# A change to a kernel

A Trainium2 kernel in raw Bass. Each change is traced through the code before it is run; then its result is given, and at the end why.

## The inputs

From the reference program:

~~~python
D_MODEL = 2048
BATCH = 1
SEQ = 256
DEPTH = 1
GRID_W = 64
CTX_LEN = 256
D_SSM = 1024
GROUP_CH = 16
SSM_GROUPS = D_SSM // GROUP_CH
SSM_STATE = 64
N_DIR = 2
DT_MIN = 1e-3
DT_MAX = 1e-1
N_HEADS = 8
HEAD_DIM = 64
V_DIM = 2 * HEAD_DIM
D_QK = N_HEADS * 2 * HEAD_DIM
D_ATTN = N_HEADS * V_DIM
ATTN_SCALE = HEAD_DIM ** -0.5
ROPE_AXIS_DIM = HEAD_DIM // 2
ROPE_BASE = 10000.0
Q_BLOCK = 128
D_FF = ((8 * D_MODEL + 3 * 256 - 1) // (3 * 256)) * 256
D_IN = D_SSM + 2 * D_QK + D_ATTN + 2 * D_MODEL
IN_SPLITS = (D_SSM, D_SSM + D_QK, D_SSM + 2 * D_QK, D_SSM + 2 * D_QK + D_ATTN,
             D_SSM + 2 * D_QK + D_ATTN + D_MODEL)
EPS = 1e-6
kernel_name = "hybrid_s5_diffattn_dit_block"
~~~

The reference program's inputs, by name, type and shape:

~~~text
x: float32 [1, 256, 2048]
c: float32 [1, 2048]
ctx: float32 [1, 256, 2048]
c_ctx: float32 [2048]
w_ada: float32 [1, 2048, 12288]
b_ada: float32 [1, 12288]
norm1_g: float32 [1, 2048]
w_in: float32 [1, 2048, 8192]
ssm_a_re: float32 [1, 2, 64, 64]
ssm_a_im: float32 [1, 2, 64, 64]
ssm_log_dt: float32 [1, 2, 64]
ssm_b_re: float32 [1, 2, 64, 64, 16]
ssm_b_im: float32 [1, 2, 64, 64, 16]
ssm_c_re: float32 [1, 2, 64, 16, 64]
ssm_c_im: float32 [1, 2, 64, 16, 64]
ssm_d: float32 [1, 1024]
w_glu: float32 [1, 1024, 1024]
b_glu: float32 [1, 1024]
lambda_q1: float32 [1, 64]
lambda_k1: float32 [1, 64]
lambda_q2: float32 [1, 64]
lambda_k2: float32 [1, 64]
subln_g: float32 [1, 128]
w_proj_ssm: float32 [1, 1024, 2048]
w_proj_attn: float32 [1, 1024, 2048]
w_out: float32 [1, 2048, 2048]
norm2_g: float32 [1, 2048]
w_ffn_in: float32 [1, 2048, 11264]
w_ffn_out: float32 [1, 5632, 2048]
norm_f_g: float32 [2048]
~~~

## The kernel

This version passes the check below. Parts that the changes do not touch are left out, as marked.

~~~python
from contextlib import ExitStack, contextmanager
import numpy as np
import concourse.bass as bass
from concourse import mybir
ALU = mybir.AluOpType
ACT = mybir.ActivationFunctionType
F32 = mybir.dt.float32
F32R = mybir.dt.float32r
I32 = mybir.dt.int32
AX_X = mybir.AxisListType.X
ds = bass.ds
P = 128
D = 2048
KT = D // P
L = 256
TT = L // P
NB = 512
SSM, G, GC, NS = 1024, 64, 16, 64
CH = 8
NCH = L // CH
H, HD = 8, 64
SCALE = HD ** -0.5
# ... lines 23 to 25 left out
EPS = 1e-6
LAM_INIT = 0.8 - 0.6
NQ = G // 4
# ... lines 29 to 33 left out
class Tally:
    def __init__(self, sem, start=0):
        self.sem, self.base, self.i, self.per, self.n = sem, start, None, 0, 0
    def tick(self, ins):
        self.n += 1
        return ins.then_inc(self.sem, 1)
# ... lines 40 to 42 left out
    def wait(self, eng):
        eng.wait_ge(self.sem, self.value())
@contextmanager
def repeat(eng, lo, hi, per):
    with eng.Fori(lo, hi) as i:
        for t, n in per.items():
            t.base += t.n - lo * n
            t.n, t.i, t.per = 0, i, n
        yield i
        for t, n in per.items():
            assert t.n == n, (t.sem, t.n, n)
    for t, n in per.items():
        t.base += hi * n
        t.n, t.i = 0, None
def layer_program(nc, a, out):
    ctx = ExitStack()
    with ctx:
        def small(name, shape, dt=F32):
            return ctx.enter_context(nc.sbuf_tensor(name, shape, dt))
        def sem(name):
            return ctx.enter_context(nc.semaphore(name))
        ident = small("ident", [P, P])
        ones = small("ones", [P, P])
# ... lines 66 to 71 left out
        modraw = small("modraw", [P, 64])
        modc = small("modc", [P, 64])
        gain2 = small("gain2", [P, KT])
        lam_t = small("lam_t", [P, 3, G])
# ... lines 76 to 84 left out
        oss = small("oss", [P, 2 * H])
        gsub = small("gsub", [P, 1])
        arena = (nc.sbuf_base + 31) // 32 * 32
        top = 202
        def at(name, kib, shape, dt=F32):
            size = int(np.prod(shape[1:])) * 4
            assert kib * KB + size <= top * KB, (name, kib, size)
            return nc.alloc_sbuf_tensor_at(name, shape, dt, offset=arena + int(kib * KB))
# ... lines 93 to 97 left out
        xin = at("xin", 96, [P, 4, D])
        xT = at("xT", 128, [P, KT, 2 * L])
# ... lines 100 to 111 left out
        ustate = at("ustate", 96, [P, 2 * NCH, 2, G])
# ... lines 113 to 126 left out
        qT = at("qT", 192, [P, H, L])
        qh = at("qh", 164, [P, 2, L])
        o_all = at("o_all", 192, [P, H, 2, P])
# ... lines 130 to 136 stand in the diff
        strip_r = at("strip_r", 104, [P, 2, 4, 15, GC])
        rmat = at("rmat", 182, [P, 2, 2, 4, CH, GC])
        rtmp = [at("rtmp0", 190, [P, NB]), at("rtmp1", 168, [P, NB])]
        strip = at("strip", 144, [GC, 2, 4, 15 * GC])
        toep = at("toep", 152, [P, 2, 4, P])
# ... lines 142 to 147 stand in the diff
        uquad = at("uquad", 165, [P, 2, 4, NCH])
        z = at("z", 192, [P, 8, L])
        zs = at("zs", 96, [P, 2, 8, L], F32R)
# ... lines 151 to 168 left out
        acc2 = at("acc2", 200, [P, NB])
# ... lines 170 to 176 left out
        ps = ctx.enter_context(nc.psum_tensor("ps", [P, 8, NB], F32))
# ... lines 178 to 186 left out
        ada2_used = sem("ada2_used")
# ... lines 188 to 190 left out
        ada_cols = sem("ada_cols")
        mod_out = sem("mod_out")
# ... lines 193 to 196 left out
        xT_mm, xT_out = sem("xT_transposed"), [sem("xT_copied0"), sem("xT_copied1")]
# ... lines 198 to 202 left out
        g_built, g_mm, g_out, e_mm, e_out = (sem(n) for n in ("g_built", "g_mm", "g_out", "e_mm", "e_out"))
        scanned = sem("scanned")
        q_out, q_rot, q_mm, qT_out = (sem(n) for n in ("q_out", "q_rot", "q_mm", "qT_out"))
        qh_in = sem("qh_in")
        s_mm, s_nm, s_exp, s_pd, t_mm, pT_out, o_mm, o_out = (
            sem(n) for n in ("scores", "neg_max_done", "probs", "pdiff_done", "p_transposed", "pT_out", "o_mm", "o_out"))
# ... lines 209 to 216 stand in the diff
        diag_done, row_mm, row_out = sem("diag_done"), sem("row_mm"), sem("row_out")
        gate_sig, ms_done, m_done, mt_mm, mt_hi, mt_lo = (
            sem(n) for n in ("gate_sig", "ms_done", "m_done", "mt_mm", "mt_hi", "mt_lo"))
# ... lines 220 to 225 left out
        dve_seq, act_seq, pool_seq = sem("dve_seq"), sem("act_seq"), sem("pool_seq")
# ... lines 227 to 230 left out
        wo_v, fi_v, fo_v = tiles(a["w_out"][0]), tiles(a["w_ffn_in"][0]), tiles(a["w_ffn_out"][0])
        WU, WQ, WK, WV, WGS, WGA = 0, 2, 4, 6, 8, 12
        M_KV, M_Q, M_GATE, M_GY, M_GLU, M_MERGE, M_WO, M_FI = 16, 48, 64, 96, 128, 136, 168, 200
# ... lines 234 to 239 stand in the diff
            cs = [cT[:, c, ds(q * 4, 4), :].unsqueeze(2).broadcast_to(shape) for c in range(2)]
            return powers, cs, buffer[:].rearrange("p (g s c) -> p g s c", g=4, s=CH)
        block = ctx.enter_context(nc.Block())
        @block.sync
        def _(sp):
# ... lines 245 to 334 left out
            sp.dma_start(normf[:], a["norm_f_g"].unsqueeze(0).broadcast_to([P, D])).then_inc(s_normf, 16)
# ... lines 336 to 339 left out
            sp.wait_ge(s_out, 16 * TT)
        @block.tensor
        def _(pe):
            mm = nc.tensor.matmul
            misc = Tally(pe_misc)
            def tr(dst, src, k):
                return nc.tensor.transpose(dst, src, ident[0:k, 0:k])
# ... lines 347 to 352 left out
            def parameters():
                pe.wait_ge(s_params, 16 * 6)
                tr(ps[:, 7, 0:G], par_in[0:G, 0], G)
                misc.tick(tr(ps[:, 7, G:2 * G], par_in[0:G, 1], G))
            def ada_blocks(i, s_list=(0, 1), between=None):
# ... lines 358 to 364 stand in the diff
                            ins = mm(ps[0:2, s, :], silu_c[:, 2 * g + k], raw[:, g % 4, k], start=(g + k == 0),
                                     stop=(g == 7 and k == 1))
                            if k:
                                ins.then_inc(ada_used, 1)
            pe.wait_ge(act_misc, 1)
            ada_blocks(0, (0,), parameters)
# ... lines 371 to 385 stand in the diff
            def item(m, slot, body):
                pe.wait_ge(lo_done, m + 1)
                for k in range(2):
                    ins = body(k, wring[:, slot])
                return ins.then_inc(mm_done, 1)
            def tokens(banks, lhs, start, stop, tls, free=None):
                def f(k, w):
                    for n, t in enumerate(tls):
                        if free and start and k == 0:
                            pe.wait_ge(*free(n))
                        hi, lo = lhs(0, k, t), lhs(1, k, t)
                        mm(ps[:, banks + n, :], hi, w[:, 0, k], start=start and k == 0, stop=False)
                        mm(ps[:, banks + n, :], hi, w[:, 1, k], start=False, stop=False)
                        ins = mm(ps[:, banks + n, :], lo, w[:, 0, k], start=False, stop=stop and k == 1)
                    return ins
                return f
# ... lines 402 to 413 left out
            def ada_reduce(b):
                pe.wait_ge(ada2_used, b * 16 + 16)
# ... lines 416 to 418 left out
                ins.then_inc(ada_cols, 1)
# ... lines 420 to 429 left out
            with pe.Fori(0, 2) as i:
                for it in range(8):
# ... lines 432 to 438 left out
                    else:
                        pe.wait_ge(uv_out, i * 4 + (it // 2 + 1))
                        pe.wait_ge(*((e_out, i * 8 + 1) if it == 1 else (u_out, i * 4 + it // 2)))
# ... lines 442 to 445 left out
                for it in range(8):
# ... lines 447 to 462 left out
                    pe.wait_ge(e_out, i * 8 + (it + 1))
# ... lines 464 to 478 left out
            def q_transposes(n):
                pe.wait_ge(q_rot, n + 1)
                for t in range(2):
                    for hh in range(4):
                        ins = tr(ps[:, 4 + t, hh * P:(hh + 1) * P], qraw[:, t, hh * P:(hh + 1) * P], P)
# ... lines 484 to 495 stand in the diff
                    ins = mm(ps[:, 2 * qt + mp, :], qh[:, mp, qt * P:(qt + 1) * P],
                             kT[:, ds(hd, 1), :].squeeze(1), start=True, stop=True)
                ins.then_inc(s_mm, 1)
            def values(hd, qt, un):
                pe.wait_ge(s_pd, un + 1)
                if not (isinstance(un, int) and un == 0):
                    pe.wait_ge(pT_out, un)
# ... lines 503 to 505 left out
                pe.wait_ge(pT_out, un + 1)
                if not (isinstance(un, int) and un == 0):
                    pe.wait_ge(o_out, un)
                for t in range(4):
# ... lines 510 to 521 stand in the diff
            def att(n, hh, first, last):
                hd = n * 2 + hh
# ... lines 524 to 539 stand in the diff
                att(n, 0, False, False)
                att(n, 1, False, False)
# ... lines 542 to 559 stand in the diff
                    for c in range(2):
                        ins = mm(ps[0:GC, 6 + g // 2, (g % 2) * 240:(g % 2) * 240 + 240],
                                 bquad[:, s, c, g],
                                 strip_r[:, c, g].rearrange("p b c -> p (b c)"), start=c == 0, stop=c == 1)
                ins.then_inc(st_mm, 1)
            def outputs(q, i, s):
                pe.wait_ge(s_toep[s], i * 128 + 128)
                pe.wait_ge(hq_done, q + 1)
                for g in range(4):
                    dst = ps[0:NCH, 4 + s, g * P:(g + 1) * P]
                    mm(dst, uquad[:, s, g], toep[:, s, g, :], start=True, stop=False)
                    for c in range(2):
                        ins = mm(dst, hq[:, s, c, g, :], rmat[:, s, c, g].rearrange("p t c -> p (t c)"),
                                 start=False, stop=c == 1)
                ins.then_inc(y_mm, 1)
            def y_turn(i):
                pe.wait_ge(yj_out, i * 2 + 2)
# ... lines 577 to 611 stand in the diff
                ins.then_inc(row_mm, 1)
            pe.wait_ge(yj_out, 16)
            for n in range(4):
                rows(diag[:, 4 * n:4 * n + 4, :].rearrange("p j n -> p (j n)"), 4, n, 1)
            pe.wait_ge(zs_lo, 1)
            pe.wait_ge(z_out, 8)
# ... lines 618 to 717 left out
        def _(act):
            af = nc.scalar.activation
            seq = Tally(act_seq)
# ... lines 721 to 727 left out
            for t in range(4):
                src = a["ctx"] if t < TT else a["x"]
                act.dma_start(xin[:, t], src[0, (t % TT) * P:(t % TT + 1) * P, :]).then_inc(s_x, 16)
            act.wait_ge(main_free, 2)
            af(silu_c[:], vcol1[:, 25:57].rearrange("p (s k) -> p k s", s=2), ACT.Silu).then_inc(act_misc, 1)
            for n, name in enumerate(("ssm_a_re", "ssm_a_im")):
                for d in range(2):
                    act.dma_start(par_in[0:G, n, d * NS:(d + 1) * NS], a[name][0, d]).then_inc(s_params, 16)
            for d in range(2):
                act.dma_start(par[d * NS:(d + 1) * NS, 0],
                              a["ssm_log_dt"][0, d:d + 1].broadcast_to([NS, G])).then_inc(s_params, 16)
            for n, name in enumerate(("lambda_q1", "lambda_k1", "lambda_q2", "lambda_k2")):
                act.dma_start(lam_in[:, n], a[name][0:1].broadcast_to([P, HD])).then_inc(s_lams, 16)
# ... lines 741 to 747 left out
            for t in range(4):
# ... lines 749 to 751 left out
                af(square[:], xin[:, t], ACT.Square, accum_out=ss[:, t:t + 1]).then_inc(s_ssq, 1)
# ... lines 753 to 758 left out
            def ada_row(s, n):
                act.wait_ge(ada_used, n * 8 + 8)
                af(mod_row[0:2, ds(n * NB, NB)], ps[0:2, s, :], ACT.Copy).then_inc(main_free, 1)
            def ada_rows(i):
                for s in range(2):
# ... lines 764 to 772 stand in the diff
                for st in range(2):
                    part = xT[:, k, st * L:(st + 1) * L]
                    af(part, part, ACT.Identity, bias=mod1[:, k, 1 - st:2 - st], scale=gain1[:, k, 1 - st:2 - st]
                       ).then_inc(h_ready, 1)
                act.wait_ge(h_ready, 2 * k + 2)
                af(hT[:, :, 0, k, :], xT[:, k, :].rearrange("p (s n) -> p s n", s=2), ACT.Copy).then_inc(h_hi, 1)
            LAND = 256
            def hi(slot, rslot, landed, free):
# ... lines 781 to 783 left out
                af(wring[:, slot, 0], raw[:, rslot], ACT.Copy).then_inc(hi_done, 1)
# ... lines 785 to 789 left out
            def mod_copy(b):
                act.wait_ge(ada_cols, b + 2)
                af(modraw[:, ds(b * 8, 8)], ps[:, 4, 0:8], ACT.Copy).then_inc(mod_out, 1)
# ... lines 793 to 796 left out
            for b in range(2):
# ... lines 798 to 803 left out
                for c in range(4):
                    af(uT[:, 4 * b + c], ps[:, c, :], ACT.Copy).then_inc(main_free, 1)
# ... lines 806 to 860 left out
            def probs(qt, un):
                act.wait_ge(s_nm, un + 1)
                for mp in range(2):
                    ins = af(prob[:, qt, mp], ps[:, 2 * qt + mp, :], ACT.Exp, bias=neg_max[:, qt, mp:mp + 1],
                             scale=SCALE, accum_out=row_sum[:, qt, mp:mp + 1])
                ins.then_inc(s_exp, 1)
            def p_out(qt, un):
                act.wait_ge(t_mm, un + 1)
                af(pT[:, qt], ps[:, 4, :].rearrange("p (t n) -> p t n", t=4), ACT.Copy).then_inc(pT_out, 1)
            def gate_out(n, bank, stages):
                act.wait_ge(mm_done, n * 8 + (M_GATE + 8))
                for t in range(TT):
# ... lines 873 to 877 left out
                    af(stage[:], ps[:, bank + t, :], ACT.Sigmoid).then_inc(gate_sig, 1)
                    act.wait_ge(gate_sig, n * 2 + (t + 1))
# ... lines 880 to 905 left out
            att(H // 2 - 1, 0, True)
            att(H // 2 - 1, 1, True)
# ... lines 908 to 917 stand in the diff
                   ps[0:GC, 6:8, 0:480].rearrange("p b (g n) -> p b g n", g=2), ACT.Copy).then_inc(st_out, 1)
            def yj_copy(s, q, i, first):
                act.wait_ge(y_mm, q + 1)
                if not first:
                    act.wait_ge(yT_mm, i)
                af(yj[:, :, s * 64:(s + 1) * 64].rearrange("p t (g c) -> p g t c", g=4),
                   ps[0:NCH, 4 + s, :].rearrange("p (g t c) -> p g t c", g=4, t=CH), ACT.Copy).then_inc(yj_out, 1)
            def gelu(i, ct):
                act.wait_ge(yT_mm, i)
                af(z[:, ds(ct, 1), :].rearrange("p o (j t) -> p (o j) t", t=CH),
                   ps[:, 0, 0:L].rearrange("p (t j) -> p j t", t=CH), ACT.Gelu_apprx_tanh).then_inc(z_out, 1)
            def spread_strip(s, q):
                act.wait_ge(st_done, q + 1)
# ... lines 931 to 941 stand in the diff
                    if k + 2 < 8:
                        hi_y(u, k + 2)
                    elif not last_unit:
# ... lines 945 to 950 left out
                yj_copy(s, q, i, isinstance(u, int) and i == 0)
                ahead(2 * j + 1)
            def y_unit(u, first, last):
# ... lines 954 to 968 stand in the diff
                act.wait_ge(row_mm, n + 1)
                af(g1row[:, n * NB:(n + 1) * NB], ps[:, 4 + n, :], ACT.Copy).then_inc(row_out, 1)
            for b in range(2):
# ... lines 972 to 981 left out
                af(ys[:, 0, 4 * b:4 * b + 4], y32[:], ACT.Copy).then_inc(ys_hi, 1)
# ... lines 983 to 998 left out
            for n in range(4):
                act.wait_ge(row_mm, 5 + n)
                af(g2row[:, n * NB:(n + 1) * NB], ps[:, 4 + n, :], ACT.Copy).then_inc(row_out, 1)
# ... lines 1002 to 1008 left out
            for n in range(4):
                act.wait_ge(h32_done, 4 * n + 4)
                af(h2T[:, 0, 4 * n:4 * n + 4], h32[:, 4 * n:4 * n + 4], ACT.Copy).then_inc(h2_hi, 1)
# ... lines 1012 to 1044 left out
        def _(dve):
            V = nc.vector
            seq = Tally(dve_seq)
            def link(ins):
                seq.tick(ins)
                seq.wait(dve)
                return ins
            tt, ts, stt, cp = V.tensor_tensor, V.tensor_scalar, V.scalar_tensor_tensor, V.tensor_copy
# ... lines 1053 to 1147 left out
            for c in range(2):
                cp(tab[0:NS, c], pw[0:NS, 0:CH, c, :].rearrange("p i g -> p g i")[:, :, ::-1])
                ins = cp(tab[NS:, c], pw[NS:, 0:CH, c, :].rearrange("p i g -> p g i"))
            ins.then_inc(tab_done, 1)
            dve.wait_ge(act_misc, 2)
# ... lines 1153 to 1161 stand in the diff
            for n in range(2):
                dve.wait_ge(xT_out[n], KT // 2)
            stt(gain1[:], mod1[:, KT:2 * KT, :], 1.0, vcol[:, 96:112].unsqueeze(2).broadcast_to([P, KT, 2]),
                ALU.add, ALU.mult).then_inc(gains, 1)
            LAND = 256
            def lo(m, slot, rslot):
                dve.wait_ge(hi_done, m + 1)
                tt(wring[:, slot, 1], raw[:, rslot], wring[:, slot, 0].bitcast(F32), ALU.subtract).then_inc(lo_done, 1)
            def ada_sum(b, t):
# ... lines 1171 to 1173 left out
                for k in range(2):
                    col = silu_c[:, 2 * (t % 8) + k, 0:1]
                    if t % 8 == 0 and k == 0:
                        dve.wait_ge(ada_cols, b + 1)
                        link(ts(dst, raw[:, pos % 4, 0], col, None, ALU.mult))
                        continue
                    if k == 0:
                        dve.wait_ge(ada2_used, b * 16 + t)
                    ins = stt(dst, raw[:, pos % 4, k], col, dst, ALU.mult, ALU.add)
                    if k:
                        ins.then_inc(ada2_used, 1)
# ... lines 1185 to 1218 left out
            with repeat(dve, 0, 2, {seq: 32 + 7 + 16}) as i:
# ... lines 1220 to 1227 left out
                for it in range(8):
# ... lines 1229 to 1236 left out
                    gsl = ds(i * 32 + 4 * it, 4)
# ... lines 1238 to 1267 left out
            def combine(qt, un):
# ... lines 1269 to 1273 left out
                stt(first_map, prob[:, qt, 1], row_inv[:, qt, 1:2], first_map, ALU.mult, ALU.add).then_inc(s_pd, 1)
            def head_out(qt, hd, un):
                dve.wait_ge(o_mm, un + 1)
                ts(o_all[:, ds(hd, 1), qt, :].squeeze(1), ps[:, 5, qt * P:(qt + 1) * P], 1.0, None, ALU.mult
                   ).then_inc(o_out, 1)
# ... lines 1279 to 1299 left out
            def queries(hd):
                seq.tick(cp(qh[0:HD, 0], qT[0:HD, ds(hd, 1), :].squeeze(1)))
                cp(qh[HD:, 1], qT[HD:, ds(hd, 1), :].squeeze(1)).then_inc(qh_in, 1)
# ... lines 1303 to 1311 left out
            att(H // 2 - 1, 0, False, True)
            att(H // 2 - 1, 1, False, True)
# ... lines 1314 to 1336 stand in the diff
                if not first:
                    dve.wait_ge(st_mm, q)
                r = rmat[:, s].rearrange("p c g t e -> p (c g) (t e)")
                st = strip_r[:].rearrange("p c g b e -> p (c g) (b e)")
                seq.tick(cp(bquad[:, s], bbar[:, :, ds(q * 4, 4), :]))
                seq.tick(cp(st[0:NS, :, 7 * GC:], r[0:NS]))
                cp(st[NS:, :, 0:8 * GC], r[NS:]).then_inc(sr_done, 1)
            def skip_in(s, q):
                dve.wait_ge(st_out, q + 1)
                link(tt(dblk[:], ident[0:GC, 0:GC].unsqueeze(1).broadcast_to([GC, 4, GC]),
# ... lines 1347 to 1369 stand in the diff
                T, C, tmp = r_parts(s, q, rtmp[1])
                o = rmat[:, s, 1, :, ::-1]
                seq.tick(tt(o, C[1], T[0], ALU.mult))
                link(tt(tmp, C[0], T[1], ALU.mult))
                link(tt(o, o, tmp, ALU.subtract))
            def g2_sum(u, t):
                pos = 2 * t + 1
                dve.wait_ge(raw_landed[pos % 4], u * 64 + (LAND + 16 * ((R_GY + pos) // 4 + 1)))
                for k in range(2):
                    col = silu_c[:, 2 * t + k, 0:1]
                    if t == 0 and k == 0:
                        dve.wait_ge(ada_cols, u + 7)
                        link(ts(acc2[:], raw[:, pos % 4, 0], col, None, ALU.mult))
                        continue
                    if k == 0:
                        dve.wait_ge(ada2_used, u * 8 + (96 + t))
                    ins = stt(acc2[:], raw[:, pos % 4, k], col, acc2[:], ALU.mult, ALU.add)
                    if k:
                        ins.then_inc(ada2_used, 1)
                    else:
                        link(ins)
            def y_quad(u, j, last, before_last, last_unit):
# ... lines 1392 to 1412 stand in the diff
                    y_quad(u, j, last and j == 3, last and j >= 2, last)
# ... lines 1414 to 1426 stand in the diff
            link(tt(modc[:, 48:64], modraw[:, 48:64], vcol[:, 80:96], ALU.add))
            def diagonals(dst, first, n):
                return tt(dst, ident[:].unsqueeze(1).broadcast_to([P, n, P]),
                          modc[:, first:first + n].unsqueeze(2).broadcast_to([P, n, P]), ALU.mult)
            dve.wait_ge(y_mm, NQ)
            diagonals(diag[:], 0, 16).then_inc(diag_done, 1)
            dve.wait_ge(zs_hi, 1)
            tt(zs[:, 1], z[:], zs[:, 0].bitcast(F32), ALU.subtract).then_inc(zs_lo, 1)
# ... lines 1435 to 1446 left out
            def turn_lo(n, b):
                dve.wait_ge(mt_hi, n)
                tt(mT[:, 1, ds(b * 4, 4), :], ps[:, 0:2, :].rearrange("p a (c n) -> p (a c) n", c=2),
                   mT[:, 0, ds(b * 4, 4), :].bitcast(F32), ALU.subtract).then_inc(mt_lo, 1)
            def merge(b, first):
                for it in range(8):
# ... lines 1453 to 1455 left out
                    if it == 4:
                        dve.wait_ge(s_gates, b * 32 + 32)
                        dve.wait_ge(mm_done, b * 8 + (M_MERGE + 4))
                        tt(m_ssm[:], ps[:, 4:6, :], gates[:, ds(b, 1), 0].squeeze(1), ALU.mult).then_inc(ms_done, 1)
# ... lines 1460 to 1462 left out
                tt(merged[:], merged[:], m_ssm[:], ALU.add).then_inc(m_done, 1)
# ... lines 1464 to 1544 left out
            for t in range(TT):
                stt(fin[:, t], x[:, t], rstd[:, t:t + 1], normf[:], ALU.mult, ALU.mult).then_inc(f_done, 1)
        @block.gpsimd
        def _(pool):
            pt = nc.gpsimd.tensor_tensor
            seq = Tally(pool_seq)
            def link(ins):
                seq.tick(ins)
                seq.wait(pool)
            def products(out_a, out_b, a1, b1, a2, b2, op_a, a3, b3, a4, b4, op_b, tmps, done):
                for n, (o, p0, p1, p2, p3, op) in enumerate(((out_a, a1, b1, a2, b2, op_a), (out_b, a3, b3, a4, b4, op_b))):
# ... lines 1556 to 1558 left out
                    if n:
                        pt(o, o, tmp, op).then_inc(done, 1)
# ... lines 1561 to 1563 left out
            def g_build(i, s, free):
                if free is not None:
                    pool.wait_ge(g_mm, free)
                gsl = ds(i * 8 + 4 * s, 4)
# ... lines 1568 to 1580 left out
            pool.wait_ge(e_out, NQ + 1)
            with repeat(pool, 1, 2 * NCH, {seq: 4}) as k:
                h = ustate[:, ds(k - 1, 1), :, :].squeeze(1)
                seq.tick(pt(scan_t[:, 0], h, lam8_t[:, 0].unsqueeze(1).broadcast_to([P, 2, G]), ALU.mult))
                link(pt(scan_t[:, 1, ::-1], h, lam8_t[:, 1:3][:, ::-1], ALU.mult))
                link(pt(scan_t[:, 0], scan_t[:, 0], scan_t[:, 1], ALU.add))
                hk = ustate[:, ds(k, 1), :, :].squeeze(1)
                link(pt(hk, hk, scan_t[:, 0], ALU.add))
# ... lines 1589 to 1595 stand in the diff
                T, C, tmp = r_parts(s, q, rtmp[0])
                o = rmat[:, s, 0, :, ::-1]
# ... lines 1598 to 1609 stand in the diff
        "w_ffn_out", "norm_f_g"]
def _rope_table():
# ... lines 1612 to 1635 left out
~~~

## The check

Each version is built for the chip and then run in the instruction-level simulator with its race detector on. The run must end, and the outputs must be finite and agree with the reference within bounds. A version can fail by a data race, a semaphore race, a deadlock, NaN or inf, wrong values, a read of memory that it has not written, or a refusal by the build. The simulator fills memory that was never written with NaN and refuses most reads of bytes that still belong to an earlier tile. The race detector takes semaphore waits and drains, with what follows from them, as order. Queue order serves between TensorE's matmuls and transposes, except in the row-tile case below; on another engine it does not order a compute instruction's write after an earlier compute instruction's read, whatever the distance. It also counts as data races, when nothing orders them, two engines on one PSUM bank and 32-partition quadrant, reads included; two matmuls from different row tiles of one tiling mode into one bank and quadrant; and two Pool instructions in which different Q7 cores both read or both write the same 16 partitions, the cores being counted from each operand's start partition. A wait on an engine's compute instruction covers its earlier compute instructions. Most reads of SBUF or PSUM bytes last written under another tensor's name are refused, padding included.

## Change 1, to the kernel above

~~~diff
--- before.py
+++ after.py
@@ -130,7 +130,7 @@
         prob = at("prob", 182, [P, 2, 2, NB])
         pT = at("pT", 160, [P, 2, 4, P])
         gate_st = [at("gate_st0", 166, [P, NB]), at("gate_st1", 168, [P, NB])]
-        osq = at("osq", 182, [P, 2 * H, P])
+        osq = at("osq", 152, [P, 2 * H, P])
         oT = at("oT", 48, [P, 2, H, L], F32R)
         c_in = at("c_in", 144, [P, 2, 8, P])
         cT = at("cT", 96, [P, 2, G, GC])
@@ -142,6 +142,7 @@
         hq = at("hq", 156, [P, 2, 2, 4, NCH])
         hq_raw = at("hq_raw", 158, [P, 2, 4, NCH])
         hq_t = at("hq_t", 159, [P, 2, 4, NCH])
+        lamq = at("lamq", 151.75, [P, 3, 4])
         yj = at("yj", 160, [NCH, CH, P])
         dblk = at("dblk", 151.5, [GC, 4, GC])
         bquad = at("bquad", 164, [P, 2, 2, 4, GC])
@@ -209,8 +210,8 @@
         o_norm, oT_mm, oT_hi, oT_lo = (sem(n) for n in ("o_norm", "oT_mm", "oT_hi", "oT_lo"))
         o_ss, o_root = sem("o_ss"), sem("o_root")
         c_mm, c_out = sem("c_mm"), sem("c_out")
-        r_built, sr_done, st_mm, st_out, st_done, hq_done, y_mm, yj_out, yT_mm, z_out = (
-            sem(n) for n in ("r_built", "strip_r_done", "strip_mm", "strip_copied", "strip_done", "hq_done", "y_mm",
+        r_built, hraw_in, sr_done, st_mm, st_out, st_done, hq_done, y_mm, yj_out, yT_mm, z_out = (
+            sem(n) for n in ("r_built", "hraw_in", "strip_r_done", "strip_mm", "strip_copied", "strip_done", "hq_done", "y_mm",
                              "yj_out", "yT_mm", "z_out"))
         zs_hi, zs_lo, glu_sig, glu_y, ys_hi, ys_lo = (
             sem(n) for n in ("zs_hi", "zs_lo", "glu_sig", "glu_y", "ys_hi", "ys_lo"))
@@ -234,6 +235,7 @@
         M_FO = M_FI + 16 * FB
         R_SHIFT1, R_SHIFT2 = 96, 128
         R_GY = M_GY + R_SHIFT1
+        o_bank = (0, 1, 4, 5)
         def r_parts(s, q, buffer):
             shape = [P, 4, CH, GC]
             powers = [tab[:, c, ds(q * 4, 4), :].unsqueeze(3).broadcast_to(shape) for c in range(2)]
@@ -358,7 +360,7 @@
                 for s in s_list:
                     pe.wait_ge(main_free, i * 2 + (s + 1))
                     for g in range(8):
-                        if between and g == 2:
+                        if between and g == 5:
                             between()
                         pe.wait_ge(raw_landed[g % 4], i * 64 + (32 * s + 16 * (g // 4) + 16))
                         for k in range(2):
@@ -371,15 +373,17 @@
             ada_blocks(0, (1,))
             ada_blocks(1)
             pe.wait_ge(x2_done, 4)
+            pe.wait_ge(e_out, 1)
             for k in range(KT):
-                if k >= 2:
-                    pe.wait_ge(xT_out[k % 2], k // 2)
+                if k >= 4:
+                    pe.wait_ge(xT_out[k % 2], k // 2 - 1)
                 for t in range(4):
-                    ins = tr(ps[:, 4 + k % 2, t * P:(t + 1) * P], xin[:, t, k * P:(k + 1) * P], P)
+                    ins = tr(ps[:, 4 + k % 4, t * P:(t + 1) * P], xin[:, t, k * P:(k + 1) * P], P)
                 ins.then_inc(xT_mm, 1)
             with pe.Fori(2, 4) as i:
                 ada_blocks(i)
             pe.wait_ge(main_free, 10)
+            pe.wait_ge(xT_out[0], KT // 2)
             for j in range(2 * KT):
                 ins = tr(ps[:, 6, 2 * j:2 * j + 2], mod_row[0:2, j * P:(j + 1) * P], 2)
             ins.then_inc(ada_cols, 1)
@@ -484,12 +488,19 @@
                 ins.then_inc(q_mm, 1)
             def h_lat(it):
                 return lambda hl, k, t: hT[:, 1, hl, 2 * it + k, t * P:(t + 1) * P]
+            def gate_item(n, k, bank, first):
+                if k == 0 and not first:
+                    pe.wait_ge(gate_sig, n * 2)
+                item(n * 8 + (M_GATE + k), k % 4, tokens(bank, h_lat(k), k == 0, k == 7, range(TT)))
             for n in range(2):
                 for it in range(8):
                     item(M_Q + 8 * n + it, it % 4, tokens(2 * n, h_lat(it), it == 0, it == 7, range(TT),
                                                           lambda t, n=n: (main_free, 31 + 2 * n + t)))
                     if n and it == 2:
                         q_transposes(0)
+            pe.wait_ge(e_out, NQ + 1)
+            gate_item(0, 0, 6, True)
+            gate_item(0, 1, 6, True)
             q_transposes(1)
             def scores(hd, qt):
                 for mp in range(2):
@@ -510,12 +521,7 @@
                     ins = mm(ps[:, 5, qt * P:(qt + 1) * P], pT[:, qt, t, :], v[:, t, ds(hd * P, P)],
                              start=t == 0, stop=t == 3)
                 ins.then_inc(o_mm, 1)
-            def gate_item(n, k, bank, first):
-                if k == 0 and not first:
-                    pe.wait_ge(gate_sig, n * 2)
-                item(n * 8 + (M_GATE + k), k % 4, tokens(bank, h_lat(k), k == 0, k == 7, range(TT)))
             pe.wait_ge(main_free, 38)
-            pe.wait_ge(e_out, NQ + 1)
             pe.wait_ge(qh_in, 1)
             scores(0, 0)
             pe.wait_ge(s_v, 16)
@@ -524,16 +530,18 @@
                 if not first:
                     pe.wait_ge(s_exp, hd * 2)
                 scores(hd, 1)
-                gate_item(n, 4 * hh, 6, first)
+                if not first:
+                    gate_item(n, 4 * hh, 6, False)
                 values(hd, 0, hd * 2)
-                gate_item(n, 4 * hh + 1, 6, first)
+                if not first:
+                    gate_item(n, 4 * hh + 1, 6, False)
                 if not last:
                     pe.wait_ge(s_exp, hd * 2 + 1)
                     pe.wait_ge(qh_in, hd + 2)
                     scores(hd + 1, 0)
-                gate_item(n, 4 * hh + 2, 6, first)
+                gate_item(n, 4 * hh + 2, 6, False)
                 values(hd, 1, hd * 2 + 1)
-                gate_item(n, 4 * hh + 3, 6, first)
+                gate_item(n, 4 * hh + 3, 6, False)
             att(0, 0, True, False)
             att(0, 1, False, False)
             with pe.Fori(1, H // 2 - 1) as n:
@@ -542,18 +550,14 @@
             att(H // 2 - 1, 0, False, False)
             att(H // 2 - 1, 1, False, True)
             pe.wait_ge(s_exp, 2 * H)
+            pe.wait_ge(o_out, 2 * H)
             pe.wait_ge(s_cin, 64)
             for n in range(2):
                 for c in range(8):
-                    ins = tr(ps[:, 2 * n + c // 4, (c % 4) * P:(c % 4 + 1) * P], c_in[:, n, c, :], P)
+                    ins = tr(ps[:, 4 * n + c // 4, (c % 4) * P:(c % 4 + 1) * P], c_in[:, n, c, :], P)
                 ins.then_inc(c_mm, 1)
-            pe.wait_ge(o_norm, 1)
-            pe.wait_ge(o_out, 16)
-            pe.wait_ge(gate_sig, 8)
-            for n in range(4):
-                for j in range(4):
-                    ins = tr(ps[:, 4 + n, j * P:(j + 1) * P], o_all[:, 2 * n + j // 2, j % 2, :], P)
-                ins.then_inc(oT_mm, 1)
+            gate_item(4, 0, 2, True)
+            gate_item(4, 1, 2, True)
             def strips(q, s):
                 pe.wait_ge(sr_done, q + 1)
                 for g in range(4):
@@ -577,35 +581,47 @@
                 for t in range(CH):
                     ins = turn(ps[:, 0, t * NCH:(t + 1) * NCH], yj[:, t, :], NCH)
                 ins.then_inc(yT_mm, 1)
-            pe.wait_ge(oT_lo, 4)
+            pe.wait_ge(gate_sig, 8)
             strips(0, 0)
+            pe.wait_ge(o_norm, 1)
+            pe.wait_ge(c_out, 2)
+            for n in range(4):
+                for j in range(4):
+                    ins = tr(ps[:, o_bank[n], j * P:(j + 1) * P], o_all[:, 2 * n + j // 2, j % 2, :], P)
+                ins.then_inc(oT_mm, 1)
+            def g2_columns(n):
+                pe.wait_ge(ada2_used, n * 8 + 96)
+                pe.wait_ge(mod_out, n + 5)
+                for c in range(4):
+                    ins = mm(ps[:, 1, c:c + 1], acc2[:, c * P:(c + 1) * P], ones[:, 0:1], start=True, stop=True)
+                ins.then_inc(ada_cols, 1)
             def y_quad(u, j, first, last):
                 i, s = u * 2 + j // 2, j % 2
                 q = u * 4 + j
                 if not last:
                     pe.wait_ge(st_out, q + 1)
                     strips(q + 1, 1 - s)
+                if first:
+                    pe.wait_ge(oT_lo, 4)
+                elif j == 0:
+                    g2_columns(u)
                 if s == 0 and not first:
                     y_turn(i - 1)
                 if not (first or (isinstance(q, int) and q < 2)):
                     pe.wait_ge(yj_out, q - 1)
                 outputs(q, i, s)
                 for k in range(2):
-                    gate_item(u + 4, 2 * j + k, 2, first)
+                    if not first:
+                        gate_item(u + 4, 2 * j + k, 2, False)
             def y_unit(u, first, last):
                 for j in range(4):
                     y_quad(u, j, first and j == 0, last and j == 3)
-                pe.wait_ge(ada2_used, u * 8 + (96 + 8))
-                pe.wait_ge(mod_out, u + 6)
-                for c in range(4):
-                    ins = mm(ps[:, 1, c:c + 1], acc2[:, c * P:(c + 1) * P], ones[:, 0:1], start=True, stop=True)
-                ins.then_inc(ada_cols, 1)
-            pe.wait_ge(c_out, 2)
             y_unit(0, True, False)
             with pe.Fori(1, 3) as unit:
                 y_unit(unit, False, False)
             y_unit(3, False, True)
             y_turn(7)
+            g2_columns(4)
             def rows(src, banks, n, wait_diag):
                 pe.wait_ge(diag_done, wait_diag)
                 ins = mm(ps[:, banks + n, :], ones[:, :], src, start=True, stop=True)
@@ -764,9 +780,11 @@
                     ada_row(s, i * 2 + s)
             with act.Fori(0, 2) as i:
                 ada_rows(i)
-            with act.Fori(0, KT // 2) as i:
-                act.wait_ge(xT_mm, i * 2 + 2)
-                af(xT[:, ds(i * 2 + 1, 1), :].squeeze(1), ps[:, 5, :], ACT.Copy).then_inc(xT_out[1], 1)
+            with act.Fori(0, KT // 4) as i:
+                for s in range(2):
+                    act.wait_ge(xT_mm, i * 4 + (2 * s + 2))
+                    af(xT[:, ds(i * 4 + (2 * s + 1), 1), :].squeeze(1), ps[:, 5 + 2 * s, :], ACT.Copy
+                       ).then_inc(xT_out[1], 1)
             with act.Fori(2, 4) as i:
                 ada_rows(i)
             def h_tile(k):
@@ -908,10 +926,6 @@
             gate_out(H // 2 - 1, 6, 2)
             act.wait_ge(o_ss, 1)
             af(oss[:], oss[:], ACT.Sqrt).then_inc(o_root, 1)
-            for n in range(4):
-                act.wait_ge(oT_mm, n + 1)
-                af(oT[:, 0, 2 * n:2 * n + 2, :], ps[:, 4 + n, :].rearrange("p (h n) -> p h n", h=2), ACT.Copy,
-                   scale=gsub[:, 0:1]).then_inc(oT_hi, 1)
             def strip_copy(s, q):
                 act.wait_ge(st_mm, q + 1)
                 af(strip[:, s].rearrange("p (b g) n -> p b g n", b=2),
@@ -931,11 +945,16 @@
                 for t in range(CH):
                     act.dma_start(toep[t * GC:(t + 1) * GC, s],
                                   strip[:, s, :, (CH - 1 - t) * GC:(CH - 1 - t) * GC + P]).then_inc(s_toep[s], 16)
+            def g2_out(n):
+                act.wait_ge(ada_cols, n + 7)
+                af(modraw[:, ds(n * 4 + 44, 4)], ps[:, 1, 0:4], ACT.Copy).then_inc(mod_out, 1)
             def y_quad(u, j, first, last, last_unit):
                 i, s = u * 2 + j // 2, j % 2
                 q = u * 4 + j
                 if not last:
                     strip_copy(1 - s, q + 1)
+                if j == 0 and not first:
+                    g2_out(u)
                 if s == 0 and not first:
                     gelu(i, i - 1)
                 def ahead(k):
@@ -954,15 +973,18 @@
                 for j in range(4):
                     y_quad(u, j, first and j == 0, last and j == 3, last)
                 gate_out(u + 4, 2, 1)
-                act.wait_ge(ada_cols, u + 8)
-                af(modraw[:, ds(u * 4 + 48, 4)], ps[:, 1, 0:4], ACT.Copy).then_inc(mod_out, 1)
             strip_copy(0, 0)
+            for n in range(4):
+                act.wait_ge(oT_mm, n + 1)
+                af(oT[:, 0, 2 * n:2 * n + 2, :], ps[:, o_bank[n], :].rearrange("p (h n) -> p h n", h=2), ACT.Copy,
+                   scale=gsub[:, 0:1]).then_inc(oT_hi, 1)
             spread_strip(0, 0)
             y_unit(0, True, False)
             with act.Fori(1, 3) as unit:
                 y_unit(unit, False, False)
             y_unit(3, False, True)
             gelu(8, 7)
+            g2_out(4)
             act.wait_ge(z_out, 8)
             af(zs[:, 0], z[:], ACT.Copy).then_inc(zs_hi, 1)
             for n in range(4):
@@ -1153,9 +1175,10 @@
             link(tt(neg_lam[:, 0:1], neg_lam[:, 3:4], neg_lam[:, 2:3], ALU.subtract))
             link(ts(neg_lam[:, 0:1], neg_lam[:, 0:1], -LAM_INIT, None, ALU.add))
             link(ts(gsub[:], vcol1[:, 24:25], 1.0 - LAM_INIT, None, ALU.mult))
-            with dve.Fori(0, KT // 2) as i:
-                dve.wait_ge(xT_mm, i * 2 + 1)
-                cp(xT[:, ds(i * 2, 1), :].squeeze(1), ps[:, 4, :]).then_inc(xT_out[0], 1)
+            with dve.Fori(0, KT // 4) as i:
+                for s in range(2):
+                    dve.wait_ge(xT_mm, i * 4 + (2 * s + 1))
+                    cp(xT[:, ds(i * 4 + 2 * s, 1), :].squeeze(1), ps[:, 4 + 2 * s, :]).then_inc(xT_out[0], 1)
             dve.wait_ge(ada_cols, 1)
             link(tt(mod1[:], ps[:, 6, 0:64].rearrange("p (j s) -> p j s", s=2),
                     vcol[:, 0:32].unsqueeze(2).broadcast_to([P, 32, 2]), ALU.add))
@@ -1314,23 +1337,17 @@
             head_out(1, H - 1, 2 * H - 1)
             dve.wait_ge(o_out, 2 * H)
             o_rows = o_all[:].rearrange("p h q e -> p (h q) e")
-            link(tt(osq[:], o_rows, o_rows, ALU.mult))
-            link(V.reduce_sum(oss[:], osq[:], AX_X))
-            ts(oss[:], oss[:], 1.0 / P, EPS, ALU.mult, ALU.add).then_inc(o_ss, 1)
-            dve.wait_ge(o_root, 1)
-            link(V.reciprocal(oss[:], oss[:]))
-            tt(o_rows, o_rows, oss[:].unsqueeze(2).broadcast_to([P, 2 * H, P]), ALU.mult).then_inc(o_norm, 1)
-            for n in range(4):
-                dve.wait_ge(oT_hi, n + 1)
-                stt(oT[:, 1, 2 * n:2 * n + 2, :], ps[:, 4 + n, :].rearrange("p (h n) -> p h n", h=2), gsub[:, 0:1],
-                    oT[:, 0, 2 * n:2 * n + 2, :].bitcast(F32), ALU.mult, ALU.subtract).then_inc(oT_lo, 1)
             dve.wait_ge(scanned, 1)
             for n in range(2):
                 dve.wait_ge(c_mm, n + 1)
                 for b in range(2):
-                    ins = ts(cT[:, n, 32 * b:32 * b + 32, :].rearrange("p g c -> p (g c)"), ps[:, 2 * n + b, :],
+                    ins = ts(cT[:, n, 32 * b:32 * b + 32, :].rearrange("p g c -> p (g c)"), ps[:, 4 * n + b, :],
                              -1.0 if n else 1.0, None, ALU.mult)
                 ins.then_inc(c_out, 1)
+            dve.wait_ge(s_mm, 2 * H)
+            link(tt(osq[:], o_rows, o_rows, ALU.mult))
+            link(V.reduce_sum(oss[:], osq[:], AX_X))
+            ts(oss[:], oss[:], 1.0 / P, EPS, ALU.mult, ALU.add).then_inc(o_ss, 1)
             def strip_in(s, q, first):
                 dve.wait_ge(r_built, q + 1)
                 seq.wait(dve)
@@ -1347,23 +1364,13 @@
                         dskip[:, ds(q * 4, 4)].unsqueeze(2).broadcast_to([GC, 4, GC]), ALU.mult))
                 mid = strip[:, s, :, 7 * GC:8 * GC]
                 tt(mid, mid, dblk[:], ALU.add).then_inc(st_done, 1)
-            def states_in(s, q):
+            def states_raw(q):
                 gsl = ds(q * 4, 4)
                 if not (isinstance(q, int) and q == 0):
                     dve.wait_ge(hq_done, q)
-                seq.tick(cp(uquad[:, s], u[:, gsl, NCH:]))
                 seq.tick(cp(hq_raw[0:NS], ustate[0:NS, NCH - 1:2 * NCH - 1, :, gsl].rearrange("p k c g -> p c g k")))
-                link(cp(hq_raw[NS:, :, :, ::-1], ustate[NS:, NCH - 1:2 * NCH - 1, :, gsl].rearrange("p k c g -> p c g k")))
-                def lam(rows, n):
-                    return lam_t[:, rows, gsl].unsqueeze(3).broadcast_to([P, n, 4, NCH])
-                seq.tick(tt(hq_t[:], hq_raw[:, ::-1], lam(slice(1, 3), 2), ALU.mult))
-                for c in range(2):
-                    ins = tt(hq[:, s, c], hq_raw[:, c], lam_t[:, 0, gsl].unsqueeze(2).broadcast_to([P, 4, NCH]), ALU.mult)
-                    if c:
-                        link(ins)
-                    else:
-                        seq.tick(ins)
-                tt(hq[:, s], hq[:, s], hq_t[:], ALU.add).then_inc(hq_done, 1)
+                cp(hq_raw[NS:, :, :, ::-1], ustate[NS:, NCH - 1:2 * NCH - 1, :, gsl].rearrange("p k c g -> p c g k")
+                   ).then_inc(hraw_in, 1)
             def r_imag(s, q, free):
                 if free is not None:
                     dve.wait_ge(y_mm, free)
@@ -1392,21 +1399,23 @@
                 s = j % 2
                 q = u * 4 + j
                 def ahead(k):
-                    g2_sum(u, k)
                     if k + 2 < 8:
                         lo(u * 8 + (M_GY + k + 2), (k + 2) % 4, 2 * (k + 2) % 4)
                     elif not last_unit:
                         lo(u * 8 + (M_GY + k + 2), (k + 2) % 4, 2 * (k - 6) % 4)
                     else:
                         lo_late(M_GLU + k - 6, k - 6)
+                    if k < 7:
+                        g2_sum(u, k + 1)
+                    elif not last_unit:
+                        g2_sum(u + 1, 0)
                 if not last:
                     skip_in(1 - s, q + 1)
-                    states_in(1 - s, q + 1)
+                    states_raw(q + 1)
                 if not before_last:
                     r_imag(s, q + 2, q + 1)
+                    strip_in(s, q + 2, False)
                 ahead(2 * j)
-                if not before_last:
-                    strip_in(s, q + 2, False)
                 ahead(2 * j + 1)
             def y_unit(u, last):
                 for j in range(4):
@@ -1414,13 +1423,21 @@
             dve.wait_ge(c_out, 2)
             dve.wait_ge(s_gspill[1], 4 * 16)
             r_imag(0, 0, None)
-            r_imag(1, 1, None)
             dve.wait_ge(scanned, 2)
             strip_in(0, 0, True)
+            dve.wait_ge(o_root, 1)
+            link(V.reciprocal(oss[:], oss[:]))
+            tt(o_rows, o_rows, oss[:].unsqueeze(2).broadcast_to([P, 2 * H, P]), ALU.mult).then_inc(o_norm, 1)
+            states_raw(0)
+            r_imag(1, 1, None)
+            strip_in(1, 1, False)
             skip_in(0, 0)
-            states_in(0, 0)
-            strip_in(1, 1, False)
-            with repeat(dve, 0, 3, {seq: 4 * 14}) as unit:
+            for n in range(4):
+                dve.wait_ge(oT_hi, n + 1)
+                stt(oT[:, 1, 2 * n:2 * n + 2, :], ps[:, o_bank[n], :].rearrange("p (h n) -> p h n", h=2), gsub[:, 0:1],
+                    oT[:, 0, 2 * n:2 * n + 2, :].bitcast(F32), ALU.mult, ALU.subtract).then_inc(oT_lo, 1)
+            g2_sum(0, 0)
+            with repeat(dve, 0, 3, {seq: 4 * 9}) as unit:
                 y_unit(unit, False)
             y_unit(3, True)
             dve.wait_ge(mod_out, 10)
@@ -1589,7 +1606,7 @@
             nc.gpsimd.memset(scan_t[:, 0, 0, 0:1], 0.0).then_inc(scanned, 1)
             nc.gpsimd.memset(strip_r[:], 0.0).then_inc(scanned, 1)
             pool.wait_ge(c_out, 2)
-            pool.wait_ge(o_norm, 1)
+            pool.wait_ge(pT_out, 2 * H)
             def r_real(s, q, free):
                 if free is not None:
                     pool.wait_ge(y_mm, free)
@@ -1598,12 +1615,26 @@
                 seq.tick(pt(o, C[0], T[0], ALU.mult))
                 link(pt(tmp, C[1], T[1], ALU.mult))
                 pt(o, o, tmp, ALU.add).then_inc(r_built, 1)
-                pool.wait_ge(r_built, q + 1)
+            def states_in(s, q):
+                pc = nc.gpsimd.tensor_copy
+                gsl = ds(q * 4, 4)
+                seq.tick(pc(uquad[:, s], u[:, gsl, NCH:]))
+                seq.tick(pc(lamq[:], lam_t[:, :, gsl]))
+                pool.wait_ge(hraw_in, q + 1)
+                seq.wait(pool)
+                seq.tick(pt(hq_t[:], hq_raw[:, ::-1], lamq[:, 1:3].unsqueeze(3).broadcast_to([P, 2, 4, NCH]), ALU.mult))
+                link(pt(hq[:, s], hq_raw[:], lamq[:, 0:1].unsqueeze(3).broadcast_to([P, 2, 4, NCH]), ALU.mult))
+                pt(hq[:, s], hq[:, s], hq_t[:], ALU.add).then_inc(hq_done, 1)
             for s in range(2):
                 r_real(s, s, None)
-            with repeat(pool, 1, NQ // 2, {seq: 4}) as i:
+                pool.wait_ge(r_built, s + 1)
+            pool.wait_ge(o_norm, 1)
+            states_in(0, 0)
+            with repeat(pool, 1, NQ // 2, {seq: 12}) as i:
                 for s in range(2):
                     r_real(s, i * 2 + s, i * 2 + (s - 1))
+                    states_in(1 - s, i * 2 + (s - 1))
+            states_in(1, NQ - 1)
 _INS = ["x", "c", "ctx", "c_ctx", "w_ada", "b_ada", "norm1_g", "w_in", "ssm_a_re", "ssm_a_im", "ssm_log_dt",
         "ssm_b_re", "ssm_b_im", "ssm_c_re", "ssm_c_im", "ssm_d", "w_glu", "b_glu", "lambda_q1", "lambda_k1",
         "lambda_q2", "lambda_k2", "subln_g", "w_proj_ssm", "w_proj_attn", "w_out", "norm2_g", "w_ffn_in",
~~~

### Trace

1. Hunks in diff order.
 - `osq` moves from 182 to 152 KiB; `lamq` is new at 151.75; `hraw_in` and `o_bank = (0, 1, 4, 5)` are new.
 - PE: `parameters` runs at g == 5. The xT transposes use banks 4..7, with waits on `e_out` and `xT_out[0]`.
 - PE: gate items (0,0) and (0,1) move before `q_transposes(1)`. C transposes go to banks 0,1,4,5. Gate items (4,0) and (4,1) move up. oT transposes use `o_bank` after `strips(0, 0)`. `g2_columns` moves to the next unit's start.
 - ACT: xT loop of four trips over banks 5 and 7; oT copies after `strip_copy(0, 0)`; `g2_out`.
 - DVE: xT over banks 4 and 6; `osq` work after the cT copies; `states_raw`; `g2_sum` one step ahead; seq 4*9.
 - Pool: `states_in`, seq 12; `pT_out` replaces `o_norm` before `r_real`.

2. xT banks. k=4 rewrites bank 4 after `xT_out[0]` >= 1, which is k=0's copy. k=6 waits 2 (k=2 is DVE's second copy). k=15 waits `xT_out[1]` >= 6, and k=11 is ACT's sixth. ACT trip 3 waits 14 and 16, and copies k=13 from bank 5 and k=15 from bank 7. Bank 6 is then reused for the mod columns after `xT_out[0]` >= 8, all even tiles. Bank 7 held the parameters' transposes; `pe.wait_ge(e_out, 1)` guards it. The line making that first increment is left out; the later `e_out` targets of 1..16 and NQ + 1 = 17 agree with one early increment.

3. Early gate items. Banks 6 and 7 follow `e_out` >= 17. The `main_free` 38 formerly waited first belongs with banks 0..3, whose earlier counts are 31 + 2n + t. Does `lo_done` 65 and 66 depend on `q_transposes(1)`? The DVE and ACT lines of that stretch are left out; wring slots 0 and 1 are free once items 60 and 61 end, so nothing printed forms a cycle. In `att(0, 0, True)`, items 0 and 1 are skipped by `if not first`, so each is issued once.

4. C transposes. Banks 0,1 need `s_exp` 16, banks 4,5 need `o_out` 16 (bank 4 was copied by `pT_out`, already waited in `values`). Gate items (4,0), (4,1) then use banks 2 and 3, free after `s_exp`. DVE reads `4 * n + b`, which matches. oT overwrites 0,1,4,5 after `c_out` >= 2. ACT and DVE use the same `o_bank[n]`, DVE after `oT_hi`.

5. PE order at the start. `strips(0, 0)` uses banks 6,7 after `gate_sig` 8. It needs `sr_done` 1: DVE reaches `strip_in(0, 0, True)` with r_built 1 from Pool, which no longer waits for `o_norm`. DVE then needs `o_root`, which ACT supplies after gate_out(3). PE's oT waits `o_norm`. ACT takes `strip_copy(0, 0)` before oT, and DVE's `skip_in(0, 0)` needs only `st_out` 1. `strips(1, 1)` needs `sr_done` 2, before `oT_lo` 4 on both queues. No cycle.

6. SBUF overlays. `osq` is 16*128*4 = 8 KiB, 152..160, over toep, hq, hq_raw and hq_t. It is written after `s_mm` 16 and `o_out` 16, and read by a linked `reduce_sum`. hq_raw is written by DVE after that link; Pool writes hq only after `o_norm`; toep DMAs follow `st_done`. `lamq` is 48 bytes past dblk's end (151.5 + 0.25) and inside c_in's 144..152; Pool writes it after `c_out` 2, so c_in is dead, and all 48 bytes are written before being read under that name. uquad (165..166) covers part of qh, last read by scores; DVE's `s_mm` 16 wait precedes `o_norm`, which Pool waits for.

7. `r_real` before `o_norm`: rmat 182..190 covers prob. prob's last readers are the transposes behind `pT_out` 16, and combine precedes those through `s_pd`. cT is ready by `c_out` 2. DVE's `r_imag(0, 0)` follows `o_out` 16 likewise. osq has left that region.

8. Pool loop: r_real ticks 2, states_in 4, twice, giving 12. With `pool.wait_ge(r_built, q + 1)` gone from the loop, does the next r_real overwrite rtmp0 while the last add reads it? Between them `states_in` runs `seq.wait(pool)` on two later copies, and a wait on an engine's compute instruction covers its earlier compute instructions. The same wait covers hq_t's reader of the previous call. lamq's readers are covered by the previous link. The Trainium skill's GPSIMD page says consecutive Pool instructions are no barrier between Q7 cores; here every operand starts at partition 0, and dependent operations have links between them.

9. Buffers by parity. In trip i=1, s=0: r_real(0, 2) waits `y_mm` 1, then states_in(1, 1). s=1: `y_mm` 2, then states_in(0, 2), whose buffer outputs(0) read. Last: r_real(1, 15) waits 14, states_in(0, 14), then states_in(1, 15), whose old user outputs(13) is within 14. hq_raw is rewritten by DVE after `hq_done` q. `hraw_in` follows the second half, covering the first. Operands are SBUF with a partition dim and three more, as the DVE form had.

10. DVE count: skip_in 1, states_raw 1, r_imag 3, strip_in 2, two g2_sums 2: nine per quad, 36 per unit, as declared. In ahead(7), `g2_sum(u + 1, 0)` still ticks one.

11. g2 chain. At u=0, k=7 DVE waits `ada_cols` 8. PE supplies it in unit 1, quad 0, after `strips(5, 1)`, needing `sr_done` 6. That strip_in belongs to quad 3 and now precedes `ahead(6)`, so there is no cycle. g2_columns(1) waits `ada2_used` 104, met by g2_sum(0, 7) in ahead(6), and mod_out 6. PE's preceding gate items 6 and 7 had their lo in ahead(4) and ahead(5). ACT's g2_out(1) waits 8 and writes columns 48..51; n=4 waits 11, writes 60..63, and mod_out reaches 10. acc2 is overwritten only after the columns' matmuls have completed.

12. Bank 1: oT used it, and `oT_lo` 4 precedes the first g2_columns. At the end, g2_out(4) comes after the last gelu, so `z_out` 8 alone does not cover it. PE however waits `zs_lo` 1, DVE's after `zs_hi`, which ACT raises after g2_out(4). The rows before it use banks 4..7. This closes.

13. Does r_imag(q+2), waiting `y_mm` q+1 ahead of `ahead(2j)`, block PE? outputs(q) needs hq_done q+1 (Pool, needing only `y_mm` q and states_raw(q)), toep from ACT, and gate items whose lo ran a quad earlier. No cycle. strip_in(q+2) needs `st_mm` q+2 from strips(q+1), issued before outputs(q).

14. Weighing: no printed fault stands. The riskiest new access is Pool's rmat and rtmp0 write ahead of `o_norm`, closed by `pool.wait_ge(pT_out, 2 * H)` with `c_out` 2. What remains open is unseen code: the first `e_out` increment, and the early gate items' `lo` order. The forecast is a pass.

Verdict before the run: it passes the check (chance of passing: 77 in 100).

### Result

The version passed the check.

## Why change 1 passed

A near version failed with a data race:

~~~text
RaceCondition: Serialization hazard (Pool instruction with Q7 core 4 reading SBUF partitions 64-79 then Pool instruction with Q7 core 0 reading SBUF partitions 64-79): the earlier instruction is Pool instruction #363 and engine Pool is only synchronized with Pool instructions through #361 when the current instruction issues; two Q7 cores both reading, or both writing, the same 16 SBUF partitions at the same time can corrupt data and hang the Pool engine (seen on trn2 hardware). Make the Pool engine wait for the earlier instruction's completion before it issues the current one.
Earlier instruction:
[cut]
~~~

From that version to this one (the hunks that bear on the fault; 9 others are left out):

~~~diff
--- before.py
+++ after.py
@@ -211,6 +211,6 @@
         o_ss, o_root = sem("o_ss"), sem("o_root")
         c_mm, c_out = sem("c_mm"), sem("c_out")
-        r_built, sr_done, st_mm, st_out, st_done, hq_done, y_mm, yj_out, yT_mm, z_out = (
-            sem(n) for n in ("r_built", "strip_r_done", "strip_mm", "strip_copied", "strip_done", "hq_done", "y_mm",
+        r_built, hraw_in, sr_done, st_mm, st_out, st_done, hq_done, y_mm, yj_out, yT_mm, z_out = (
+            sem(n) for n in ("r_built", "hraw_in", "strip_r_done", "strip_mm", "strip_copied", "strip_done", "hq_done", "y_mm",
                              "yj_out", "yT_mm", "z_out"))
         zs_hi, zs_lo, glu_sig, glu_y, ys_hi, ys_lo = (
@@ -1360,4 +1365,11 @@
                 mid = strip[:, s, :, 7 * GC:8 * GC]
                 tt(mid, mid, dblk[:], ALU.add).then_inc(st_done, 1)
+            def states_raw(q):
+                gsl = ds(q * 4, 4)
+                if not (isinstance(q, int) and q == 0):
+                    dve.wait_ge(hq_done, q)
+                seq.tick(cp(hq_raw[0:NS], ustate[0:NS, NCH - 1:2 * NCH - 1, :, gsl].rearrange("p k c g -> p c g k")))
+                cp(hq_raw[NS:, :, :, ::-1], ustate[NS:, NCH - 1:2 * NCH - 1, :, gsl].rearrange("p k c g -> p c g k")
+                   ).then_inc(hraw_in, 1)
             def r_imag(s, q, free):
                 if free is not None:
@@ -1395,6 +1406,11 @@
                     else:
                         lo_late(M_GLU + k - 6, k - 6)
+                    if k < 7:
+                        g2_sum(u, k + 1)
+                    elif not last_unit:
+                        g2_sum(u + 1, 0)
                 if not last:
                     skip_in(1 - s, q + 1)
+                    states_raw(q + 1)
                 if not before_last:
                     r_imag(s, q + 2, q + 1)
@@ -1413,4 +1429,5 @@
             link(V.reciprocal(oss[:], oss[:]))
             tt(o_rows, o_rows, oss[:].unsqueeze(2).broadcast_to([P, 2 * H, P]), ALU.mult).then_inc(o_norm, 1)
+            states_raw(0)
             r_imag(1, 1, None)
             strip_in(1, 1, False)
@@ -1603,6 +1621,6 @@
                 seq.tick(pc(uquad[:, s], u[:, gsl, NCH:]))
                 seq.tick(pc(lamq[:], lam_t[:, :, gsl]))
-                seq.tick(pc(hq_raw[0:NS], ustate[0:NS, NCH - 1:2 * NCH - 1, :, gsl].rearrange("p k c g -> p c g k")))
-                link(pc(hq_raw[NS:, :, :, ::-1], ustate[NS:, NCH - 1:2 * NCH - 1, :, gsl].rearrange("p k c g -> p c g k")))
+                pool.wait_ge(hraw_in, q + 1)
+                seq.wait(pool)
                 seq.tick(pt(hq_t[:], hq_raw[:, ::-1], lamq[:, 1:3].unsqueeze(3).broadcast_to([P, 2, 4, NCH]), ALU.mult))
                 link(pt(hq[:, s], hq_raw[:], lamq[:, 0:1].unsqueeze(3).broadcast_to([P, 2, 4, NCH]), ALU.mult))
~~~

The riskiest move takes the state computation from VectorE to Pool. Its copies `hq_raw[0:NS]` and `hq_raw[NS:]` work on half the partitions, and the second starts at partition 64.

The check's rule, repeated by the message, is that two Pool instructions must not let different Q7 cores read, or write, the same 16 partitions unless a wait or an explicit drain separates them. Cores count from the operand's start partition. In the near version Pool ran `seq.tick(pc(uquad[:, s], ...))`, `seq.tick(pc(lamq[:], ...))` and both half copies with no wait between them. A full-height copy gives partitions 64-79 to core 4; the `NS:` copy gives them to core 0. That matches the message's cores and partitions. The earlier instruction is likely the `uquad` or `lamq` copy; the message's cut leaves its name out.

In this version `states_raw` does both halves on VectorE, and its last copy carries `.then_inc(hraw_in, 1)`. Pool runs `pool.wait_ge(hraw_in, q + 1)` before reading `hq_raw`. Every operand of its printed `r_real` and `states_in` starts at partition 0, so each core keeps its own 16 partitions. `seq.wait(pool)` finishes the two copies before the multiplies. VectorE in turn waits `hq_done` q before overwriting `hq_raw`.

On a chip. No chip run of this version is shown, and a pass in the simulator leaves that open.

The trace in hindsight. The forecast was right. Step 8 decided it: "every operand starts at partition 0" closes the fault the near version met, though it argued from stale reads more than from two cores on one range. Step 9 is false in "Operands are SBUF with a partition dim and three more, as the DVE form had": the `uquad` copy is [P, 4, NCH] and the `lamq` copy [P, 3, 4], two more each, and the old multiply into `hq[:, s, c]` also had two. Steps 2 and 3 rested on left-out lines, the first `e_out` increment and the early `lo_done` counts; the pass settles both for the simulator. The other recounted numbers hold: 12 Pool ticks per trip, 9 per VectorE quad.

To carry over. When work moves onto Pool, check each operand's start partition against its neighbours on that queue: a copy starting at partition 64 beside a full-height one needs a completion wait or an explicit drain between them, or another engine.
